# A change to a kernel

A Trainium2 kernel in Tile for eight cores. Each change is traced through the code before it is run; then its result is given, and at the end why.

## The inputs

From the reference program:

~~~python
D_MODEL = 1024
BATCH = 1
SEQ = 512
DEPTH = 1
CHUNK = 64
RET_HEADS = 8
RET_QK_DIM = 64
RET_V_DIM = 128
DSA_HEADS = 8
DSA_HEAD_DIM = 64
DSA_KV_LATENT = 128
IDX_HEADS = 8
IDX_DIM = 64
IDX_TOPK = 256
Q_BLOCK = 128
N_BUCKETS = 32
MAX_DISTANCE = 128
N_GROUPS = 4
EXPERTS_PER_GROUP = 4
N_EXPERTS = N_GROUPS * EXPERTS_PER_GROUP
EXPERT_FF = 256
EXPERT_TOPK = 2
MOE_BLOCK = 4096
ROPE_BASE = 10000.0
NORM_EPS = 1e-6
GN_EPS = 1e-5
IN_SPLITS = (RET_HEADS * RET_QK_DIM, RET_HEADS * RET_QK_DIM, RET_HEADS * RET_V_DIM, RET_HEADS * RET_V_DIM,
             DSA_HEADS * DSA_HEAD_DIM, DSA_KV_LATENT, IDX_HEADS * IDX_DIM, IDX_DIM, IDX_HEADS)
D_IN = sum(IN_SPLITS)
kernel_name = "chunk_causal_retention_dsa_hmoe_block"
_drawn_inputs = setup_float32
def setup_float32(seed: int = 0) -> dict:
    key = jax.random.key(0)
    ks = jax.random.split(key, 24)
    f = jnp.float32
    L, D = DEPTH, D_MODEL
    RV = RET_HEADS * RET_V_DIM
    DV = DSA_HEADS * DSA_HEAD_DIM
    def nrm(k, shape, scale):
        return jax.random.normal(k, shape, f) * scale
    def gain(k, shape):
        return 1.0 + 0.05 * jax.random.normal(k, shape, f)
    return {
        "x": nrm(ks[0], (BATCH, SEQ, D), 1.0),
        "c": nrm(ks[1], (BATCH, D), 1.0),
        "w_ada": nrm(ks[2], (L, D, 6 * D), 0.5 * D ** -0.5),
        "b_ada": nrm(ks[3], (L, 6 * D), 0.01),
        "norm_mix_g": gain(ks[4], (L, D)),
        "w_in": nrm(ks[5], (L, D, D_IN), D ** -0.5),
        "ret_gn_g": gain(ks[6], (L, RV)),
        "dsa_kv_norm_g": gain(ks[7], (L, DSA_KV_LATENT)),
        "w_dsa_kv_up": nrm(ks[8], (L, DSA_KV_LATENT, 2 * DSA_HEAD_DIM), DSA_KV_LATENT ** -0.5),
        "rel_bias": nrm(ks[9], (N_BUCKETS, DSA_HEADS), 0.5),
        "w_ret_out": nrm(ks[10], (L, RV, D), RV ** -0.5),
        "w_dsa_out": nrm(ks[11], (L, DV, D), DV ** -0.5),
        "w_gate": nrm(ks[12], (L, D, 2 * D), D ** -0.5),
        "b_gate": nrm(ks[13], (L, 2 * D), 0.01),
        "w_o": nrm(ks[14], (L, D, D), D ** -0.5),
        "norm_ffn_g": gain(ks[15], (L, D)),
        "w_group_router": nrm(ks[16], (L, D, N_GROUPS), D ** -0.5),
        "b_group_router": nrm(ks[17], (L, N_GROUPS), 0.01),
        "w_expert_router": nrm(ks[18], (L, D, N_EXPERTS), D ** -0.5),
        "b_expert_router": nrm(ks[19], (L, N_EXPERTS), 0.01),
        "w_exp_gate": nrm(ks[20], (L, N_EXPERTS, D, EXPERT_FF), D ** -0.5),
        "w_exp_up": nrm(ks[21], (L, N_EXPERTS, D, EXPERT_FF), D ** -0.5),
        "w_exp_down": nrm(ks[22], (L, N_EXPERTS, EXPERT_FF, D), EXPERT_FF ** -0.5),
        "norm_final_g": gain(ks[23], (D,)),
    }
def setup_float32(seed=0):
    import zlib
    import numpy as np
    out = dict(_drawn_inputs(seed))
    spreads = {}
    factors = {'b_ada': 4.94,
     'norm_mix_g': 3.725,
     'ret_gn_g': 8.0,
     'dsa_kv_norm_g': 8.0,
     'rel_bias': 4.734,
     'b_gate': 8.0,
     'norm_ffn_g': 3.402,
     'b_group_router': 8.0,
     'b_expert_router': 35.953}
    for name, (base, spread) in spreads.items():
        noise = np.random.default_rng([zlib.crc32(name.encode()), seed]).standard_normal(out[name].shape)
        drawn = base * np.exp(spread * noise) if base else spread * noise
        out[name] = __import__('jax').numpy.asarray(drawn.astype(out[name].dtype))
    for name, factor in factors.items():
        out[name] = (out[name] * factor).astype(out[name].dtype)
    return out
def setup_inputs():
    return {k: jnp.asarray(v).astype(jnp.bfloat16) for k, v in setup_float32(0).items()}
~~~

## The kernel

This version passes the check below. Parts that the changes do not touch are left out, as marked.

~~~python
import math
import ml_dtypes
import numpy as np
import concourse.bass as bass
from concourse import mybir
AF = mybir.ActivationFunctionType
ALU = mybir.AluOpType
AX = mybir.AxisListType
BF = mybir.dt.bfloat16
F16 = mybir.dt.float16
F32 = mybir.dt.float32
I16 = mybir.dt.int16
ALL = [list(range(8))]
RING = ("core_a", "core_b", "hbm")
NEG = -30000.0
NBIAS = 584
ROUNDS = 4
LEVELS = 5 ** ROUNDS
def input_shard_spec():
    return {
        "c": (None, RING),
        "w_ada": (None, RING, None),
        "w_gate": (None, None, RING),
        "b_gate": (None, RING),
        "ret_gn_g": (None, RING),
        "w_exp_gate": (None, RING, None, None),
        "w_exp_up": (None, RING, None, None),
        "w_exp_down": (None, RING, None, None),
    }
def _rel_bucket(rel):
    n = np.abs(rel)
    nf = np.maximum(n, 1).astype(np.float32)
    large = 8 + (np.log(nf / np.float32(8)) / np.float32(math.log(128 / 8)) * np.float32(8)).astype(np.int32)
    large = np.minimum(large, 15)
    return (rel > 0).astype(np.int32) * 16 + np.where(n < 8, n, large)
def _tables():
# ... lines 37 to 39 left out
    E = np.zeros((128, 4, 128))
# ... lines 41 to 68 left out
        sg = -1.0 if d < 32 else 1.0
# ... lines 70 to 74 left out
    cos, sin = np.tile(np.cos(ang), (2, 1)), np.tile(np.sin(ang), (2, 1))
# ... lines 76 to 84 left out
    t["iota"] = np.tile(np.arange(8), (128, 1))
# ... lines 86 to 91 left out
    order = ["ones", "hm", "hq", "iota", "adm", "Em", "neg0", "perm", "rs", "cen"]
# ... lines 93 to 103 left out
        lg = np.log(1.0 - 2.0 ** (-5.0 - h))
# ... lines 105 to 113 left out
    gsel = np.zeros((8, 16, 256))
# ... lines 115 to 119 left out
SHARE = dict(
    rl="C8", wa2="C8", w2="C8", ys="D8", wvgg="D8", wa1="G4", hfg="I4", wA="E20", wo="E20", wdo="B8",
    P="G4", hid="G4", sl="H4", PT="I4", hb="I4", sd="H4",
    hf="f2a", u32="f2a", mixa="f2a", hgf="f2b", xn="f2b", mixb="f2b", t1="f2a", t2x="f2b", hot="hg", ysum0="f2a", ysum1="f2b", u2f="f2c", junk="f2c", vf="f2c", vm="f2d", xoT="f2g", Ef="f2e", gb="f2e",
)
def kernel(tc, ins, outs):
    nc = tc.nc
    V, S, G, T, SP = nc.vector, nc.scalar, nc.gpsimd, nc.tensor, nc.sync
# ... lines 128 to 133 left out
    gsel_d = nc.inline_tensor(gsel_np, name="gsel_tbl")
    coef_d = nc.inline_tensor(coef_np, name="coef_tbl")
    scr = nc.dram_tensor("bias_scr", [8, NBIAS], BF)
# ... lines 137 to 139 left out
    wada = ins["w_ada"].rearrange("l p d -> (l p) d")
    win = ins["w_in"].rearrange("l (k p) d -> p (l k) d", p=128)
    from contextlib import ExitStack
    with ExitStack() as es:
        sb = es.enter_context(tc.sbuf_pool(name="sb", bufs=1))
        pp = es.enter_context(tc.psum_pool(name="pp", bufs=4))
        def st(shape, dt, name):
            return sb.tile(shape, dt, name=name, tag=SHARE.get(name, name))
        def ps(shape, name, dt=F32, tag="ps"):
            return pp.tile(shape, dt, name=name, tag=tag)
        m1 = st([128, 16], F32, "m1"); m1g = st([128, 8, 16], F32, "m1g")
        m2 = st([128, 32], F32, "m2"); m2g = st([128, 8, 32], F32, "m2g")
        dq_s = st([128, 8, 64], F16, "dq_s"); dq_r = st([128, 8, 64], F16, "dq_r")
        ikx = st([128, 64], F32, "ikx"); ikg = st([128, 8, 64], F32, "ikg")
        lax = st([128, 64], F16, "lax"); lag = st([128, 8, 64], F16, "lag")
        uo = st([128, 2, 8, 64], F16, "uo"); uG = st([128, 8, 8, 64], F16, "uG")
        rt_s = st([128, 8, 64], F16, "rt_s"); rt_r = st([128, 8, 64], F16, "rt_r")
        gt_s = st([128, 8, 2, 64], F16, "gt_s"); gt_r = st([128, 8, 2, 64], F16, "gt_r")
        rbs = st([128, 64], F32, "rbs"); rbg = st([128, 8, 64], F32, "rbg")
        u2 = [st([128, 4, 64], BF, f"u2{i}") for i in range(2)]; ug = [st([128, 8, 4, 64], BF, f"ug{i}") for i in range(2)]
        gT = st([16, 64], F16, "gT"); gTg = st([16, 8, 64], F16, "gTg")
        PCS = ((0, 4), (4, 7), (7, 8))
        yr = [st([128, 8, b - a, 64], BF, f"yr{i}") for i, (a, b) in enumerate(PCS)]
        os_ = st([64, 1024], BF, "os_"); w13 = st([128, 2, 2, 8, 256], BF, "w13")
        og = w13[0:64].rearrange("p a b k f -> p (a b k f)").rearrange("p (r d) -> p r d", r=8)
        cc = es.enter_context(tc.collective(
            replica_groups=ALL,
            shared_outs=[t[:] for t in (m1g, m2g, ikg, lag, uG, rt_r, dq_r, gt_r, ug[0], ug[1], rbg, gTg, yr[0], yr[1], yr[2])] + [og],
            sems=17))
        sems = list(cc.sems)
        def gather(dst, src, i):
            inc = cc.remote_dma_broadcast_einops(dst, src, remote_sem=sems[i], repeat="R p f -> S p R f")
            cc.wait_inc(sems[i], inc, acquire=[dst])
        def a2a(dst, src, i):
            inc = cc.remote_dma_broadcast_einops(dst, src, remote_sem=sems[i], rearrange="R p S f -> S p R f")
            cc.wait_inc(sems[i], inc, acquire=[dst])
        def gate(ap):
            G.memset(ap, 0.0)
        es.enter_context(tc.manual_schedule())
# ... lines 179 to 185 left out
        crow = st([1, 128], BF, "crow")
        SP.dma_start(crow[:], ins["c"][:, :])
        S.dma_start(identb[:], idb_d[:, :])
        for nm_, r0, n in (("b_ada", 32, 48), ("norm_mix_g", 8, 8), ("norm_ffn_g", 16, 8), ("b_gate", 80, 2), ("ret_gn_g", 82, 1), ("dsa_kv_norm_g", 83, 1)):
# ... lines 190 to 193 left out
        pid = SP.partition_id()
# ... lines 195 to 204 left out
        SP.dma_start(blob[:, :nc2], blob_d[:, :nc2])
        def C(nm_):
            a, n = cols[nm_]
            return blob[:, a:a + n]
# ... lines 209 to 224 left out
        mhalf = st([128, 8], F32, "mhalf")
# ... lines 226 to 232 left out
        V.memset(lo[:], 0.0)
        def heat(n):
            wps = ps([128, 256], "wps", tag="lg")
            for _ in range(n):
                T.matmul(wps[:], warm[:, 0:128], warm[:], start=True, stop=True)
# ... lines 238 to 274 left out
        ident = st([128, 128], F16, "ident")
# ... lines 276 to 288 left out
        for a in (1, 0):
            ks = slice(4 * a, 4 * a + 4)
            V.tensor_tensor(xn[:, ks], xoT[:, ks], rb[:].unsqueeze(1).to_broadcast([128, 4, 64]), op=ALU.mult)
        def modu(eng, ks, n):
            eng.tensor_tensor(u32[:, ks], xn[:, ks], gs1[:, ks].unsqueeze(2).to_broadcast([128, n, 64]), op=ALU.mult)
            eng.tensor_tensor(u32[:, ks], u32[:, ks], mod1[:, 0, ks].unsqueeze(2).to_broadcast([128, n, 64]), op=ALU.add)
        def lohalf(eng, ks):
            eng.tensor_tensor(uo[:, 1, ks], u32[:, ks], uo[:, 0, ks], op=ALU.subtract)
        ka, kb, kc = slice(0, 4), slice(4, 6), slice(6, 8)
# ... lines 298 to 301 left out
        for ks in (kc, ka, kb):
# ... lines 303 to 313 left out
        gate(blob[0:1, nc2:nc2 + 2])
        def loadw(dst, src, nk, wid):
            for k in range(nk):
                for c in range(0, wid, 512):
                    SP.dma_start(dst[:, k, c:c + 512], src[:, k, c:c + 512])
# ... lines 319 to 340 left out
            up = ps([8, b - a], f"up{a}", tag="lg")
# ... lines 342 to 348 left out
        wg = wvgg[:, :, 2:4].rearrange("p k a b -> p k (a b)")
# ... lines 350 to 372 left out
        def spm(t):
            W = 128 * (t + 1)
            sp_ = ps([128, W], f"sp{t}", tag="lg")
            T.matmul(sp_[:], iqbd[:, t].rearrange("p a b c -> p (a b c)"), ikf[:, 0:2 * (t + 1)], start=True, stop=True)
            if t % 2:
                S.activation(rl[:, t, :W], sp_[:], AF.Relu)
            else:
                V.tensor_scalar(rl[:, t, :W], sp_[:], 0.0, None, op0=ALU.max)
        def scm(t):
            W = 128 * (t + 1)
            T.matmul(scp[:, :W], wsel[:, t].rearrange("p a b c -> p (a b c)"), rl[:, t, :W], start=(t == 3), stop=(t == 1))
# ... lines 384 to 443 left out
        E = C("Em")
        def uk(k):
            return uG[:, :, k]
        bgh = st([128, 2], F32, "bgh")
# ... lines 448 to 485 left out
        wrt = st([128, 8, 20], BF, "wrt")
# ... lines 487 to 492 left out
        dvp = ps([128, 4, 128], "dvp")
# ... lines 494 to 511 left out
        for par in range(2):
            pr = slice(par * 64, par * 64 + 64)
            S.copy(dqbd[pr, :, par], dq_r[pr].rearrange("p (m a) (t q) -> p a t m q", a=2, t=4)[:, par])
        gp_ = ps([128, 512], "gp_", tag="lg")
        for k in range(4):
            T.matmul(gp_[:], wvg[:, k, 1], uk(k), start=(k == 0), stop=False)
        sd = st([128, 4, 512], F16, "sd")
        for t in range(4):
            W = 512 - 128 * t
            rsp = ps([128, W], f"rsp{t}")
            T.matmul(rsp[:], qkT[1][:, t * 128:(t + 1) * 128], qkT[0][:, t * 128:], start=True, stop=True)
            S.copy(sd[:, t, :W], rsp[:])
            G.tensor_tensor(sd[:, t, 0:128], sd[:, t, 0:128], cs[:, 1024:1152], op=ALU.mult)
            if t == 2:
                for k in range(4, 8):
                    T.matmul(gp_[:], wvg[:, k, 1], uk(k), start=False, stop=(k == 7))
        for n in (2, 3):
            G.tensor_scalar(rv[:, n, 0:4 - n], rv[:, 0, 0:4 - n], gam[:, n:n + 1], None, op0=ALU.mult)
        S.activation(rv[:, 1, 0:3], rvp[:, 0:3], AF.Copy, scale=gam[:, 1:2])
        gth = st([128, 512], F16, "gth"); gf = st([128, 512], F16, "gf")
        S.activation(gth[:], gp_[:], AF.Tanh, scale=0.5)
        S.activation(gf[:], gp_[:], AF.Copy, scale=gnh[:])
        v2 = st([128, 4, 128], F16, "v2")
        S.copy(v2[:], dvp[:])
        lgs = {}
        for t in (3, 2, 1, 0):
            W = 128 * (t + 1)
            lg = ps([128, W], f"lg{t}", tag="lg")
            T.matmul(lg[:], dqbd[:, t].rearrange("p a b c -> p (a b c)"), dkT[:, :W], start=True, stop=False)
            T.matmul(lg[:], C("perm"), ush[:, 384 - 128 * t:384 - 128 * t + W], start=False, stop=False)
            if t == 0:
                T.matmul(lg[:], E[:, 0:128], C("neg0"), start=False, stop=True)
            lgs[t] = lg
            if t == 1:
                for t2_ in (3, 2, 1):
                    T.matmul(lgs[t2_][:], E[:, t2_ * 128:(t2_ + 1) * 128], msk[:, :128 * (t2_ + 1)], start=False, stop=True)
        rop = ps([128, 4, 128], "rop")
        for m in range(4):
            for t in range(m + 1):
                T.matmul(rop[:, m], sd[:, t, (m - t) * 128:(m - t + 1) * 128], rv[:, m - t, t], start=(t == 0), stop=(t == m))
        rsum = st([128, 4], F32, "rsum"); rjk = st([128, 128], BF, "rjk"); rmu = st([128, 2, 4], F32, "rmu")
        for m in range(4):
            S.activation(rjk[:], rop[:, m], AF.Square, accum_out=rsum[:, m:m + 1])
        G.tensor_scalar(rmu[:, 0], rsum[:], 1.0 / 128, 1e-5, op0=ALU.mult, op1=ALU.add)
        G.tensor_tensor(rmu[:, 1], rmu[:, 0], mhalf[:, 0:4], op=ALU.pow)
        gg0 = ps([128, 8, 64], "gg0")
        for k in range(8):
            T.matmul(gg0[:], wg[:, k, 0:128], uk(k), start=(k == 0), stop=(k == 7))
        P = st([128, 4, 512], F16, "P")
        nm = st([128, 4], F32, "nm"); sm = st([128, 4], F32, "sm"); ri = st([128, 4], F32, "ri")
        dgr = st([128, 4, 128], F16, "dgr")
        PT = st([128, 4, 4, 128], F16, "PT")
        rdg = st([128, 4, 128], F16, "rdg")
        onp = ps([128, 512], "onp")
        order = (3, 2, 1, 0)
        def rden(t):
            V.reciprocal(ri[:, t:t + 1], sm[:, t:t + 1])
            V.tensor_scalar(dgr[:, t], ident[:], ri[:, t:t + 1], None, op0=ALU.mult)
        on = st([128, 4, 128], F16, "on")
        for t in order:
            W = 128 * (t + 1)
            V.tensor_reduce(nm[:, t:t + 1], lgs[t][:], axis=AX.X, op=ALU.max, negate=True)
            S.activation(P[:, t, :W], lgs[t][:], AF.Exp, bias=nm[:, t:t + 1], accum_out=sm[:, t:t + 1])
            if t == 3:
                S.copy(on[:], rop[:])
        sg = st([128, 512], F16, "sg")
        V.scalar_tensor_tensor(sg[:], gth[:], 1.0, gf[:], op0=ALU.add, op1=ALU.mult)
        op_ = ps([128, 4, 2, 4, 16], "op_")
        ptps = {}
        def trp(t):
            ptps[t] = ps([128, t + 1, 128], f"ptp{t}", tag="lg")
            for k in range(t + 1):
                T.matmul(ptps[t][:, k], P[:, t, k * 128:(k + 1) * 128], dgr[:, t], start=True, stop=True)
        def ptc(t):
            (S.copy if t in (3, 1) else V.tensor_copy)(PT[:, t, 0:t + 1], ptps[t][:])
        def pv(t):
            for k in range(t + 1):
                T.matmul(op_[:, t].rearrange("p a b c -> p (a b c)"), v2[:, k], PT[:, t, k], start=(k == 0), stop=(k == t))
        rden(3)
        for m in range(4):
            V.tensor_scalar(rdg[:, m], ident[:], rmu[:, 1, m:m + 1], None, op0=ALU.mult)
        rden(2)
        trp(3)
        for m in range(4):
            T.matmul(onp[:, m * 128:(m + 1) * 128], on[:, m], rdg[:, m], start=True, stop=True)
        ptc(3)
        V.tensor_tensor(rt_s[:].rearrange("p c (j i) -> p j c i", j=8), onp[:].rearrange("p (j c i) -> p j c i", j=8, c=8),
                        sg[:].rearrange("p (c j i) -> p j c i", j=8, c=8), op=ALU.mult)
        a2a(rt_r[:], rt_s[:], 4)
        rden(1)
        rden(0)
        trp(2)
        ptc(2)
        S.activation(gt_s[:, :, 0], gg0[:], AF.Tanh, bias=bgh[:, 0:1], scale=0.5)
        gg1 = ps([128, 8, 64], "gg1")
        for k in range(8):
            T.matmul(gg1[:], wg[:, k, 128:256], uk(k), start=(k == 0), stop=(k == 7))
            if k == 3:
                trp(1)
                trp(0)
                ptc(1)
                ptc(0)
        S.activation(gt_s[:, :, 1], gg1[:], AF.Tanh, bias=bgh[:, 1:2], scale=0.5)
        a2a(gt_r[:].rearrange("p r m q -> p r (m q)"), gt_s[:].rearrange("p r m q -> p r (m q)"), 5)
        for t in order:
            pv(t)
        mps2 = ps([128, 32, 2], "mps2")
        for m in range(32):
            T.matmul(mps2[:, m], wa2[:, m * 128:(m + 1) * 128], scT[:], start=True, stop=True)
        odT = st([128, 4, 4, 16], F16, "odT")
        for par in range(2):
            pr = slice(par * 64, par * 64 + 64)
            S.copy(odT[pr].rearrange("p m t q -> p t m q"), op_[pr, :, par])
        m2t = st([128, 32, 2], F32, "m2t")
        S.copy(m2t[:], mps2[:])
        G.tensor_tensor(m2[:], m2t[:, :, 0], m2t[:, :, 1], op=ALU.add)
        gather(m2g[:], m2[:], 6)
        ydp = ps([128, 8, 64], "ydp")
        for d in range(8):
            for k in range(4):
                T.matmul(ydp[:, d], wdo[:, k, d * 128:(d + 1) * 128], odT[:, k].rearrange("p a b -> p (a b)"), start=(k == 0), stop=(k == 3))
        yrp = [ps([128, 4, 64], f"yrp{i}") for i in range(2)]
        for d in range(8):
            for k in range(8):
                T.matmul(yrp[d // 4][:, d % 4], wret[:, k, d * 128:(d + 1) * 128], rt_r[:, k], start=(k == 0), stop=(k == 7))
        SP.dma_start(wrt[:, :, 0:4], ins["w_group_router"].rearrange("l (k p) d -> p (l k) d", p=128))
        SP.dma_start(wrt[:, :, 4:20], ins["w_expert_router"].rearrange("l (k p) d -> p (l k) d", p=128))
        brt = st([1, 20], BF, "brt")
        SP.dma_start(brt[:, 0:4], ins["b_group_router"][:, :])
        SP.dma_start(brt[:, 4:20], ins["b_expert_router"][:, :])
        gsel = st([16, 256], F16, "gsel")
        SP.dma_start(gsel[:], gsel_d[bass.ds(pid, 1)].rearrange("o b m -> b (o m)"))
        w1, w3 = w13[:, 0], w13[:, 1]
        gfin = st([64, 1024], BF, "gfin")
        gfa = ins["norm_final_g"][:]
        w2 = st([128, 2, 2, 1024], BF, "w2")
        for e in range(2):
            for a, b in ((0, 2), (2, 4), (4, 6), (6, 8)):
                SP.dma_start(w1[:, e, a:b], ins["w_exp_gate"][0, e].rearrange("(k p) f -> p k f", p=128)[:, a:b])
            for a, b in ((0, 2), (2, 4), (4, 6), (6, 8)):
                SP.dma_start(w3[:, e, a:b], ins["w_exp_up"][0, e].rearrange("(k p) f -> p k f", p=128)[:, a:b])
        gv = gt_r[:].rearrange("p r m q -> p (r m) q")
        mixa = st([128, 8, 64], F32, "mixa")
        mixb = st([128, 8, 64], F32, "mixb")
        mix = st([128, 8, 64], F16, "mix")
        V.scalar_tensor_tensor(mixb[:], gv[:, 8:16], 1.0, ydp[:], op0=ALU.add, op1=ALU.mult)
        for a in range(2):
            ks = slice(4 * a, 4 * a + 4)
            V.scalar_tensor_tensor(mixa[:, ks], gv[:, ks], 1.0, yrp[a][:], op0=ALU.add, op1=ALU.mult)
            V.tensor_tensor(mix[:, ks], mixa[:, ks], mixb[:, ks], op=ALU.add)
        aop = [ps([128, 4, 64], f"aop{i}") for i in range(2)]
        for a in range(2):
# ... lines 664 to 667 left out
        m2f = mod2[:].rearrange("p s k -> p (s k)")
        V.tensor_reduce(m2f, m2g[:].rearrange("p r m -> p m r"), axis=AX.X, op=ALU.add)
        V.tensor_tensor(m2f, m2f, vT[:, 48:80], op=ALU.add)
        g1h = st([128, 8], F32, "g1h")
        V.tensor_scalar(g1h[:], mod2[:, 0], 0.5, None, op0=ALU.mult)
        gs2 = st([128, 8], F32, "gs2")
        V.scalar_tensor_tensor(gs2[:], mod2[:, 2], 1.0, vT[:, 16:24], op0=ALU.add, op1=ALU.mult)
        shf = st([128, 8], F16, "shf")
        V.tensor_copy(shf[:], mod2[:, 1])
        cpp = ps([128, 8, 64], "cpp")
        cst = st([128, 8], F32, "cst")
        def cterm(e):
            for i in range(4 * e, 4 * e + 4):
                for k in range(8):
                    T.matmul(cpp[:, i], (w1, w3)[i % 2][:, e, k, (i // 2 % 2) * 128:(i // 2 % 2 + 1) * 128], shf[:, k:k + 1].to_broadcast([128, 64]), start=(k == 0), stop=(k == 7))
        h = st([128, 8, 64], F32, "h")
        sq = st([128, 8, 64], BF, "sq")
        hg = st([128, 8, 64], F32, "hg")
        sp2 = ps([64, 1], "ssp2")
        for a in range(2):
            ks = slice(4 * a, 4 * a + 4)
            for k in range(4 * a, 4 * a + 4):
                V.scalar_tensor_tensor(h[:, k], aop[a][:, k - 4 * a], g1h[:, k:k + 1], xoT[:, k], op0=ALU.mult, op1=ALU.add)
            S.activation(sq[:, ks], h[:, ks], AF.Square)
            V.tensor_tensor(u2[a][:], h[:, ks], gs2[:, ks].unsqueeze(2).to_broadcast([128, 4, 64]), op=ALU.mult)
            gather(ug[a][:].rearrange("p r k q -> p r (k q)"), u2[a][:].rearrange("p k q -> p (k q)"), 7 + 5 * a)
            if not a:
                cterm(0)
            for k in range(4 * a, 4 * a + 4):
                T.matmul(sp2[:], sq[:, k], C("ones")[:, 0:1], start=(k == 0), stop=(k == 7))
        gate(w2[0:1, 0, 0, 0:2])
        for e in range(2):
            for f in range(2):
                for a in (0, 512):
                    SP.dma_start(w2[:, e, f, a:a + 512], ins["w_exp_down"][0, e, f * 128:(f + 1) * 128, a:a + 512])
        SP.dma_start(gfin[:], bass.AP(tensor=gfa.tensor, offset=0, ap=[[0, 64], [1, 1024]]))
        V.tensor_tensor(hg[:], h[:], gs2[:].unsqueeze(2).to_broadcast([128, 8, 64]), op=ALU.mult)
        mse = st([64, 2], F32, "mse")
        S.activation(mse[:, 0:1], sp2[:], AF.Copy, bias=1e-6, scale=1.0 / 1024)
        G.tensor_tensor(mse[:, 1:2], mse[:, 0:1], mhalf[0:64, 0:1], op=ALU.pow)
        dgx = st([64, 64], F32, "dgx")
        V.tensor_scalar(dgx[:], identf[0:64, 0:64], mse[:, 1:2], None, op0=ALU.mult)
        heat(6)
        rbx = ps([128, 64], "rbx")
        T.matmul(rbx[:], onesf[0:64, :], dgx[:], start=True, stop=True)
        S.copy(rbs[:], rbx[:])
        gather(rbg[:], rbs[:], 16)
        rbf = rbg[:].rearrange("p r q -> p (r q)")
        u2f = st([128, 8, 64], F32, "u2f")
        V.tensor_tensor(hg[:], hg[:], rbx[:].unsqueeze(1).to_broadcast([128, 8, 64]), op=ALU.mult)
        V.tensor_tensor(u2f[:], hg[:], mod2[:, 1].unsqueeze(2).to_broadcast([128, 8, 64]), op=ALU.add)
        g2d = st([128, 8, 128], F16, "g2d")
        h16 = st([128, 8, 64], F16, "h16")
        wrf = st([128, 8, 20], F32, "wrf")
        G.tensor_copy(wrf[:], wrt[:])
        brf = st([1, 20], F32, "brf")
        G.tensor_copy(brf[:], brt[:])
        G.tensor_copy(h16[:], h[:])
        hps = [ps([64, (b - a) * 128], f"hps{i}") for i, (a, b) in enumerate(PCS)]
        hid = st([128, 4, 512], BF, "hid")
        gb = st([128, 2, 512], BF, "gb")
        sl = st([128, 4, 512], BF, "sl")
        hb = st([128, 4, 512], BF, "hb")
        gts = st([64, 16], F16, "gts")
        def router():
            rp_ = ps([64, 20], "rp_")
            for k in range(8):
                T.matmul(rp_[:], u2f[:, k], wrf[:, k], start=(k == 0), stop=False)
            T.matmul(rp_[:], onesf[0:1, 0:64], brf[:], start=False, stop=True)
            gl = st([64, 20], F32, "gl")
            V.tensor_copy(gl[:], rp_[:])
            gmx = st([64, 1], F32, "gmx")
            V.tensor_reduce(gmx[:], gl[:, 0:4], axis=AX.X, op=ALU.max, negate=True)
            ge = st([64, 4], F32, "ge"); gse = st([64, 1], F32, "gse"); gpr = st([64, 1], F32, "gpr")
            S.activation(ge[:], gl[:, 0:4], AF.Exp, bias=gmx[:], accum_out=gse[:])
            gm = st([64, 4], F32, "gm")
            V.tensor_scalar(gm[:], gl[:, 0:4], gmx[:], 0.0, op0=ALU.add, op1=ALU.is_lt)
            el = st([64, 4, 4], F32, "el")
            V.scalar_tensor_tensor(el[:], gm[:].unsqueeze(2).to_broadcast([64, 4, 4]), -1e30, gl[:, 4:20].rearrange("p (a b) -> p a b", a=4), op0=ALU.mult, op1=ALU.add)
            t8 = st([64, 8], F32, "t8")
            V.max(t8[:], el[:].rearrange("p a b -> p (a b)"))
            nv1 = st([64, 1], F32, "nv1")
            V.tensor_scalar(nv1[:], t8[:, 0:1], -1.0, None, op0=ALU.mult)
            ee = st([64, 16], F32, "ee")
            S.activation(ee[:], el[:].rearrange("p a b -> p (a b)"), AF.Exp, bias=nv1[:])
            ew = st([64, 16], F32, "ew"); es1 = st([64, 1], F32, "es1")
            V.scalar_tensor_tensor(ew[:], el[:].rearrange("p a b -> p (a b)"), t8[:, 1:2], ee[:], op0=ALU.is_ge, op1=ALU.mult, accum_out=es1[:])
            V.tensor_tensor(gpr[:], es1[:], gse[:], op=ALU.mult)
            V.reciprocal(gpr[:], gpr[:])
            V.tensor_scalar(gts[:], ew[:], gpr[:], None, op0=ALU.mult)
        pabs = {}
        def mm(i, w, ks):
            e, f = i // 2, i % 2
            if 0 in ks:
                pabs[i, w] = ps([128, 512], f"p{w}{i}", tag="lg")
            for k in ks:
                T.matmul(pabs[i, w][:], (w1, w3)[w][:, e, k, f * 128:(f + 1) * 128], ug[k // 4][:, :, k % 4], start=(k == 0), stop=(k == 7))
        S.copy(cst[:, 0:4], cpp[:, 0:4, 0])
        t1 = st([128, 512], F32, "t1"); t2x = st([128, 512], F32, "t2x")
        for k in range(8):
            G.tensor_scalar(g2d[:, k], ident[:], mod2[:, 3, k:k + 1], None, op0=ALU.mult)
        for ks in (range(0, 4), range(4, 8)):
            for i in range(2):
                for w in range(2):
                    mm(i, w, ks)
            if ks[0] == 0:
                router()
            else:
                cterm(1)
                S.copy(cst[:, 4:8], cpp[:, 4:8, 0])
        for i in range(4):
            e = i // 2
            if i >= 2:
                for w in range(2):
                    mm(i, w, range(8))
            V.tensor_tensor(t1[:], pabs[i, 0][:], rbf, op=ALU.mult)
            S.activation(sl[:, i], t1[:], AF.Silu, bias=cst[:, 2 * i:2 * i + 1])
            V.tensor_tensor(t2x[:], pabs[i, 1][:], rbf, op=ALU.mult)
            V.scalar_tensor_tensor(hb[:, i], t2x[:], cst[:, 2 * i + 1:2 * i + 2], sl[:, i], op0=ALU.add, op1=ALU.mult)
            if i == 0:
                gtp = ps([16, 64], "gtp", F16)
                T.transpose(gtp[:], gts[:], ident[0:64, 0:64])
                V.tensor_copy(gT[:], gtp[:])
                gather(gTg[:], gT[:], 8)
            if i == 2:
                for e2 in range(2):
                    gbp = ps([128, 512], f"gbp{e2}")
                    T.matmul(gbp[:], gsel[:, e2 * 128:(e2 + 1) * 128], gTg[:].rearrange("p r q -> p (r q)"), start=True, stop=True)
                    S.copy(gb[:, e2], gbp[:])
                for j in range(2):
                    V.tensor_tensor(hid[:, j], hb[:, j], gb[:, 0], op=ALU.mult)
            if i >= 2:
                V.tensor_tensor(hid[:, i], hb[:, i], gb[:, 1], op=ALU.mult)
        for i, (a, b) in enumerate(PCS):
            for k in range(a, b):
                T.matmul(hps[i][:, (k - a) * 128:(k - a + 1) * 128], h16[:, k], ident[:], start=(k == a), stop=False)
        yst = st([128, 4096], BF, "ys")
        yps = {}
        def ymm(d, f):
            T.matmul(yps[d][:].rearrange("p a b -> p (a b)"), w2[:, f // 2, f % 2, d * 128:(d + 1) * 128], hid[:, f], start=(f == 0), stop=(f == 3))
        for i, (a, b) in enumerate(PCS):
            yv = yst[:, 512 * a:512 * b].rearrange("p (r k q) -> p r k q", r=8, q=64)
            for d in range(a, b):
                if d == 0:
                    for d2 in range(2):
                        yps[d2] = ps([128, 8, 64], f"yp{d2}", tag="lg")
                        for f in range(3):
                            ymm(d2, f)
                elif d > 1:
                    yps[d] = ps([128, 8, 64], f"yp{d}", tag="lg")
                    for f in range(3):
                        ymm(d, f)
                ymm(d, 3)
                yp = yps[d]
                if d in (3, 6, 7):
                    S.copy(yv[:, 0:4, d - a], yp[:, 0:4])
                    V.tensor_copy(yv[:, 4:8, d - a], yp[:, 4:8])
                else:
                    (V.tensor_copy if d % 2 else S.copy)(yv[:, :, d - a], yp[:])
            a2a(yr[i][:].rearrange("p r k q -> p r (k q)"), yst[:, 512 * a:512 * b].rearrange("p (r f) -> p r f", r=8), (9, 10, 11)[i])
        hfg = st([64, 1024], F32, "hfg")
        sj = st([64, 512], BF, "sj")
        fs = st([64, 5], F32, "fs")
        for i, (a, b) in enumerate(PCS):
            nr = 8
            src = yr[i]
            if i < 2:
                nr = 4
                src = st([128, 4, b - a, 64], F16, f"ysum{i}")
                V.tensor_tensor(src[:], yr[i][:, 0:4], yr[i][:, 4:8], op=ALU.add)
            for k in range(a, b):
                for r in range(nr):
                    T.matmul(hps[i][:, (k - a) * 128:(k - a + 1) * 128], src[:, r, k - a], g2d[:, k], start=False, stop=(k == b - 1 and r == nr - 1))
            n = (b - a) * 128
            S.activation(sj[:, :n], hps[i][:], AF.Square, scale=1.0 / 32, accum_out=fs[:, i:i + 1])
            V.tensor_tensor(hfg[:, a * 128:b * 128], hps[i][:], gfin[:, a * 128:b * 128], op=ALU.mult)
            if i == 1:
                G.tensor_scalar(fs[:, 3:4], fs[:, 0:1], fs[:, 1:2], 1e-6, op0=ALU.add, op1=ALU.add)
        G.tensor_tensor(fs[:, 2:3], fs[:, 2:3], fs[:, 3:4], op=ALU.add)
        G.tensor_tensor(fs[:, 4:5], fs[:, 2:3], mhalf[0:64, 0:1], op=ALU.pow)
        S.activation(os_[:, 0:384], hfg[:, 0:384], AF.Copy, scale=fs[:, 4:5])
        V.tensor_scalar(os_[:, 384:1024], hfg[:, 384:1024], fs[:, 4:5], None, op0=ALU.mult)
        oj = out2.rearrange("(j c i) d -> j i c d", j=8, c=8)
        for a in range(2):
            gather(og[32 * a:32 * a + 32], os_[32 * a:32 * a + 32, :], 14 + a)
            for j in range(4 * a, 4 * a + 4):
                (SP, S)[j % 2].dma_start(oj[j], og[j * 8:j * 8 + 8])
~~~

## The check

Each version is built for the chip and then run in the instruction-level simulator with its race detector on. The run must end, and the outputs must be finite and agree with the reference within bounds. A version can fail by a data race, a semaphore race, a deadlock, NaN or inf, wrong values, a read of memory that it has not written, or a refusal by the build. The simulator fills memory that was never written with NaN and refuses most reads of bytes that still belong to an earlier tile. Tile gives a tile its slot at its first write; tiles of one tag take their slots in the order in which the code first writes them, while other ready work may be reordered; a deadlock over slots is found when the kernel is built. The race detector takes semaphore waits and drains, with what follows from them, as order. Queue order serves between TensorE's matmuls and transposes, except in the row-tile case below; on another engine it does not order a compute instruction's write after an earlier compute instruction's read, whatever the distance. It also counts as data races, when nothing orders them, two engines on one PSUM bank and 32-partition quadrant, reads included; two matmuls from different row tiles of one tiling mode into one bank and quadrant; and two Pool instructions in which different Q7 cores both read or both write the same 16 partitions, the cores being counted from each operand's start partition. A wait on an engine's compute instruction covers its earlier compute instructions. Most reads of SBUF or PSUM bytes last written under another tensor's name are refused, padding included.

## Change 1, to the kernel above

~~~diff
--- before.py
+++ after.py
@@ -158,14 +158,14 @@
         rbs = st([128, 64], F32, "rbs"); rbg = st([128, 8, 64], F32, "rbg")
         u2 = [st([128, 4, 64], BF, f"u2{i}") for i in range(2)]; ug = [st([128, 8, 4, 64], BF, f"ug{i}") for i in range(2)]
         gT = st([16, 64], F16, "gT"); gTg = st([16, 8, 64], F16, "gTg")
-        PCS = ((0, 4), (4, 7), (7, 8))
+        PCS = ((0, 4), (4, 6), (6, 7), (7, 8))
         yr = [st([128, 8, b - a, 64], BF, f"yr{i}") for i, (a, b) in enumerate(PCS)]
         os_ = st([64, 1024], BF, "os_"); w13 = st([128, 2, 2, 8, 256], BF, "w13")
         og = w13[0:64].rearrange("p a b k f -> p (a b k f)").rearrange("p (r d) -> p r d", r=8)
         cc = es.enter_context(tc.collective(
             replica_groups=ALL,
-            shared_outs=[t[:] for t in (m1g, m2g, ikg, lag, uG, rt_r, dq_r, gt_r, ug[0], ug[1], rbg, gTg, yr[0], yr[1], yr[2])] + [og],
-            sems=17))
+            shared_outs=[t[:] for t in (m1g, m2g, ikg, lag, uG, rt_r, dq_r, gt_r, ug[0], ug[1], rbg, gTg, *yr)] + [og],
+            sems=18))
         sems = list(cc.sems)
         def gather(dst, src, i):
             inc = cc.remote_dma_broadcast_einops(dst, src, remote_sem=sems[i], repeat="R p f -> S p R f")
@@ -532,7 +532,6 @@
         S.activation(gth[:], gp_[:], AF.Tanh, scale=0.5)
         S.activation(gf[:], gp_[:], AF.Copy, scale=gnh[:])
         v2 = st([128, 4, 128], F16, "v2")
-        S.copy(v2[:], dvp[:])
         lgs = {}
         for t in (3, 2, 1, 0):
             W = 128 * (t + 1)
@@ -550,69 +549,70 @@
             for t in range(m + 1):
                 T.matmul(rop[:, m], sd[:, t, (m - t) * 128:(m - t + 1) * 128], rv[:, m - t, t], start=(t == 0), stop=(t == m))
         rsum = st([128, 4], F32, "rsum"); rjk = st([128, 128], BF, "rjk"); rmu = st([128, 2, 4], F32, "rmu")
-        for m in range(4):
-            S.activation(rjk[:], rop[:, m], AF.Square, accum_out=rsum[:, m:m + 1])
-        G.tensor_scalar(rmu[:, 0], rsum[:], 1.0 / 128, 1e-5, op0=ALU.mult, op1=ALU.add)
-        G.tensor_tensor(rmu[:, 1], rmu[:, 0], mhalf[:, 0:4], op=ALU.pow)
-        gg0 = ps([128, 8, 64], "gg0")
-        for k in range(8):
-            T.matmul(gg0[:], wg[:, k, 0:128], uk(k), start=(k == 0), stop=(k == 7))
         P = st([128, 4, 512], F16, "P")
         nm = st([128, 4], F32, "nm"); sm = st([128, 4], F32, "sm"); ri = st([128, 4], F32, "ri")
         dgr = st([128, 4, 128], F16, "dgr")
         PT = st([128, 4, 4, 128], F16, "PT")
         rdg = st([128, 4, 128], F16, "rdg")
-        onp = ps([128, 512], "onp")
+        on = st([128, 4, 128], F16, "on")
+        sg = st([128, 512], F16, "sg")
+        ptps = {}
         order = (3, 2, 1, 0)
         def rden(t):
             V.reciprocal(ri[:, t:t + 1], sm[:, t:t + 1])
             V.tensor_scalar(dgr[:, t], ident[:], ri[:, t:t + 1], None, op0=ALU.mult)
-        on = st([128, 4, 128], F16, "on")
-        for t in order:
+        def soft(t):
             W = 128 * (t + 1)
             V.tensor_reduce(nm[:, t:t + 1], lgs[t][:], axis=AX.X, op=ALU.max, negate=True)
             S.activation(P[:, t, :W], lgs[t][:], AF.Exp, bias=nm[:, t:t + 1], accum_out=sm[:, t:t + 1])
-            if t == 3:
-                S.copy(on[:], rop[:])
-        sg = st([128, 512], F16, "sg")
-        V.scalar_tensor_tensor(sg[:], gth[:], 1.0, gf[:], op0=ALU.add, op1=ALU.mult)
-        op_ = ps([128, 4, 2, 4, 16], "op_")
-        ptps = {}
         def trp(t):
             ptps[t] = ps([128, t + 1, 128], f"ptp{t}", tag="lg")
             for k in range(t + 1):
                 T.matmul(ptps[t][:, k], P[:, t, k * 128:(k + 1) * 128], dgr[:, t], start=True, stop=True)
         def ptc(t):
             (S.copy if t in (3, 1) else V.tensor_copy)(PT[:, t, 0:t + 1], ptps[t][:])
+        soft(3)
+        S.copy(on[:], rop[:])
+        for t in (2, 1, 0):
+            soft(t)
+        S.copy(v2[:], dvp[:])
+        gg = [ps([128, 8, 64], f"gg{m}") for m in range(2)]
+        def ggm(m, ks):
+            for k in ks:
+                T.matmul(gg[m][:], wg[:, k, m * 128:(m + 1) * 128], uk(k), start=(k == 0), stop=(k == 7))
+        ggm(0, range(8))
+        for m in range(4):
+            V.scalar_tensor_tensor(rjk[:], on[:, m], 1.0, on[:, m], op0=ALU.mult, op1=ALU.mult, accum_out=rsum[:, m:m + 1])
+        G.tensor_scalar(rmu[:, 0], rsum[:], 1.0 / 128, 1e-5, op0=ALU.mult, op1=ALU.add)
+        G.tensor_tensor(rmu[:, 1], rmu[:, 0], mhalf[:, 0:4], op=ALU.pow)
+        S.activation(gt_s[:, :, 0], gg[0][:], AF.Tanh, bias=bgh[:, 0:1], scale=0.5)
+        for t in (3, 2, 1):
+            rden(t)
+        for t in (3, 2, 1):
+            trp(t)
+        ggm(1, range(2))
+        ptc(3)
+        for m in range(4):
+            V.tensor_scalar(rdg[:, m], ident[:], rmu[:, 1, m:m + 1], None, op0=ALU.mult)
+        V.scalar_tensor_tensor(sg[:], gth[:], 1.0, gf[:], op0=ALU.add, op1=ALU.mult)
+        rden(0)
+        onp = ps([128, 512], "onp")
+        for m in range(4):
+            T.matmul(onp[:, m * 128:(m + 1) * 128], on[:, m], rdg[:, m], start=True, stop=True)
+        trp(0)
+        ggm(1, range(2, 8))
+        ptc(2)
+        V.tensor_tensor(rt_s[:].rearrange("p c (j i) -> p j c i", j=8), onp[:].rearrange("p (j c i) -> p j c i", j=8, c=8),
+                        sg[:].rearrange("p (c j i) -> p j c i", j=8, c=8), op=ALU.mult)
+        a2a(rt_r[:], rt_s[:], 4)
+        ptc(1)
+        ptc(0)
+        S.activation(gt_s[:, :, 1], gg[1][:], AF.Tanh, bias=bgh[:, 1:2], scale=0.5)
+        a2a(gt_r[:].rearrange("p r m q -> p r (m q)"), gt_s[:].rearrange("p r m q -> p r (m q)"), 5)
+        op_ = ps([128, 4, 2, 4, 16], "op_")
         def pv(t):
             for k in range(t + 1):
                 T.matmul(op_[:, t].rearrange("p a b c -> p (a b c)"), v2[:, k], PT[:, t, k], start=(k == 0), stop=(k == t))
-        rden(3)
-        for m in range(4):
-            V.tensor_scalar(rdg[:, m], ident[:], rmu[:, 1, m:m + 1], None, op0=ALU.mult)
-        rden(2)
-        trp(3)
-        for m in range(4):
-            T.matmul(onp[:, m * 128:(m + 1) * 128], on[:, m], rdg[:, m], start=True, stop=True)
-        ptc(3)
-        V.tensor_tensor(rt_s[:].rearrange("p c (j i) -> p j c i", j=8), onp[:].rearrange("p (j c i) -> p j c i", j=8, c=8),
-                        sg[:].rearrange("p (c j i) -> p j c i", j=8, c=8), op=ALU.mult)
-        a2a(rt_r[:], rt_s[:], 4)
-        rden(1)
-        rden(0)
-        trp(2)
-        ptc(2)
-        S.activation(gt_s[:, :, 0], gg0[:], AF.Tanh, bias=bgh[:, 0:1], scale=0.5)
-        gg1 = ps([128, 8, 64], "gg1")
-        for k in range(8):
-            T.matmul(gg1[:], wg[:, k, 128:256], uk(k), start=(k == 0), stop=(k == 7))
-            if k == 3:
-                trp(1)
-                trp(0)
-                ptc(1)
-                ptc(0)
-        S.activation(gt_s[:, :, 1], gg1[:], AF.Tanh, bias=bgh[:, 1:2], scale=0.5)
-        a2a(gt_r[:].rearrange("p r m q -> p r (m q)"), gt_s[:].rearrange("p r m q -> p r (m q)"), 5)
         for t in order:
             pv(t)
         mps2 = ps([128, 32, 2], "mps2")
@@ -634,22 +634,17 @@
         for d in range(8):
             for k in range(8):
                 T.matmul(yrp[d // 4][:, d % 4], wret[:, k, d * 128:(d + 1) * 128], rt_r[:, k], start=(k == 0), stop=(k == 7))
-        SP.dma_start(wrt[:, :, 0:4], ins["w_group_router"].rearrange("l (k p) d -> p (l k) d", p=128))
-        SP.dma_start(wrt[:, :, 4:20], ins["w_expert_router"].rearrange("l (k p) d -> p (l k) d", p=128))
+        w1, w3 = w13[:, 0], w13[:, 1]
+        def load13(e):
+            for wi, nm_ in enumerate(("w_exp_gate", "w_exp_up")):
+                for a, b in ((0, 2), (2, 4), (4, 6), (6, 8)):
+                    SP.dma_start(w13[:, wi, e, a:b], ins[nm_][0, e].rearrange("(k p) f -> p k f", p=128)[:, a:b])
+        load13(0)
         brt = st([1, 20], BF, "brt")
-        SP.dma_start(brt[:, 0:4], ins["b_group_router"][:, :])
-        SP.dma_start(brt[:, 4:20], ins["b_expert_router"][:, :])
         gsel = st([16, 256], F16, "gsel")
-        SP.dma_start(gsel[:], gsel_d[bass.ds(pid, 1)].rearrange("o b m -> b (o m)"))
-        w1, w3 = w13[:, 0], w13[:, 1]
         gfin = st([64, 1024], BF, "gfin")
         gfa = ins["norm_final_g"][:]
         w2 = st([128, 2, 2, 1024], BF, "w2")
-        for e in range(2):
-            for a, b in ((0, 2), (2, 4), (4, 6), (6, 8)):
-                SP.dma_start(w1[:, e, a:b], ins["w_exp_gate"][0, e].rearrange("(k p) f -> p k f", p=128)[:, a:b])
-            for a, b in ((0, 2), (2, 4), (4, 6), (6, 8)):
-                SP.dma_start(w3[:, e, a:b], ins["w_exp_up"][0, e].rearrange("(k p) f -> p k f", p=128)[:, a:b])
         gv = gt_r[:].rearrange("p r m q -> p (r m) q")
         mixa = st([128, 8, 64], F32, "mixa")
         mixb = st([128, 8, 64], F32, "mixb")
@@ -679,7 +674,7 @@
         def cterm(e):
             for i in range(4 * e, 4 * e + 4):
                 for k in range(8):
-                    T.matmul(cpp[:, i], (w1, w3)[i % 2][:, e, k, (i // 2 % 2) * 128:(i // 2 % 2 + 1) * 128], shf[:, k:k + 1].to_broadcast([128, 64]), start=(k == 0), stop=(k == 7))
+                    T.matmul(cpp[:, i, 0:64 - 62 * e], (w1, w3)[i % 2][:, e, k, (i // 2 % 2) * 128:(i // 2 % 2 + 1) * 128], shf[:, k:k + 1].to_broadcast([128, 64 - 62 * e]), start=(k == 0), stop=(k == 7))
         h = st([128, 8, 64], F32, "h")
         sq = st([128, 8, 64], BF, "sq")
         hg = st([128, 8, 64], F32, "hg")
@@ -695,7 +690,13 @@
                 cterm(0)
             for k in range(4 * a, 4 * a + 4):
                 T.matmul(sp2[:], sq[:, k], C("ones")[:, 0:1], start=(k == 0), stop=(k == 7))
-        gate(w2[0:1, 0, 0, 0:2])
+        gate(w13[0:1, 0, 1, 0, 0:2])
+        load13(1)
+        SP.dma_start(wrt[:, :, 0:4], ins["w_group_router"].rearrange("l (k p) d -> p (l k) d", p=128))
+        SP.dma_start(wrt[:, :, 4:20], ins["w_expert_router"].rearrange("l (k p) d -> p (l k) d", p=128))
+        SP.dma_start(brt[:, 0:4], ins["b_group_router"][:, :])
+        SP.dma_start(brt[:, 4:20], ins["b_expert_router"][:, :])
+        SP.dma_start(gsel[:], gsel_d[bass.ds(pid, 1)].rearrange("o b m -> b (o m)"))
         for e in range(2):
             for f in range(2):
                 for a in (0, 512):
@@ -723,7 +724,6 @@
         brf = st([1, 20], F32, "brf")
         G.tensor_copy(brf[:], brt[:])
         G.tensor_copy(h16[:], h[:])
-        hps = [ps([64, (b - a) * 128], f"hps{i}") for i, (a, b) in enumerate(PCS)]
         hid = st([128, 4, 512], BF, "hid")
         gb = st([128, 2, 512], BF, "gb")
         sl = st([128, 4, 512], BF, "sl")
@@ -770,13 +770,12 @@
             for i in range(2):
                 for w in range(2):
                     mm(i, w, ks)
-            if ks[0] == 0:
-                router()
-            else:
+        router()
+        for i in range(4):
+            e = i // 2
+            if i == 2:
                 cterm(1)
                 S.copy(cst[:, 4:8], cpp[:, 4:8, 0])
-        for i in range(4):
-            e = i // 2
             if i >= 2:
                 for w in range(2):
                     mm(i, w, range(8))
@@ -798,43 +797,45 @@
                     V.tensor_tensor(hid[:, j], hb[:, j], gb[:, 0], op=ALU.mult)
             if i >= 2:
                 V.tensor_tensor(hid[:, i], hb[:, i], gb[:, 1], op=ALU.mult)
-        for i, (a, b) in enumerate(PCS):
-            for k in range(a, b):
-                T.matmul(hps[i][:, (k - a) * 128:(k - a + 1) * 128], h16[:, k], ident[:], start=(k == a), stop=False)
         yst = st([128, 4096], BF, "ys")
         yps = {}
-        def ymm(d, f):
-            T.matmul(yps[d][:].rearrange("p a b -> p (a b)"), w2[:, f // 2, f % 2, d * 128:(d + 1) * 128], hid[:, f], start=(f == 0), stop=(f == 3))
+        def ymm(d, f, hv=None):
+            rhs = hid[:, f] if hv is None else hid[:, f, hv * 256:hv * 256 + 256]
+            T.matmul(yps[d, hv][:].rearrange("p a b -> p (a b)"), w2[:, f // 2, f % 2, d * 128:(d + 1) * 128], rhs, start=(f == 0), stop=(f == 3))
+        ysum = st([128, 4, 4, 64], F16, "ysum0")
         for i, (a, b) in enumerate(PCS):
             yv = yst[:, 512 * a:512 * b].rearrange("p (r k q) -> p r k q", r=8, q=64)
             for d in range(a, b):
                 if d == 0:
                     for d2 in range(2):
-                        yps[d2] = ps([128, 8, 64], f"yp{d2}", tag="lg")
+                        yps[d2, None] = ps([128, 8, 64], f"yp{d2}", tag="lg")
                         for f in range(3):
                             ymm(d2, f)
+                elif d == 7:
+                    V.tensor_tensor(ysum[:], yr[0][:, 0:4], yr[0][:, 4:8], op=ALU.add)
+                    for hv in range(2):
+                        yps[d, hv] = ps([128, 4, 64], f"yp{d}{hv}", tag="lg")
+                        for f in range(4):
+                            ymm(d, f, hv)
+                        (V.tensor_copy, S.copy)[hv](yv[:, 4 * hv:4 * hv + 4, 0], yps[d, hv][:])
+                    continue
                 elif d > 1:
-                    yps[d] = ps([128, 8, 64], f"yp{d}", tag="lg")
+                    yps[d, None] = ps([128, 8, 64], f"yp{d}", tag="lg")
                     for f in range(3):
                         ymm(d, f)
                 ymm(d, 3)
-                yp = yps[d]
-                if d in (3, 6, 7):
-                    S.copy(yv[:, 0:4, d - a], yp[:, 0:4])
-                    V.tensor_copy(yv[:, 4:8, d - a], yp[:, 4:8])
-                else:
-                    (V.tensor_copy if d % 2 else S.copy)(yv[:, :, d - a], yp[:])
-            a2a(yr[i][:].rearrange("p r k q -> p r (k q)"), yst[:, 512 * a:512 * b].rearrange("p (r f) -> p r f", r=8), (9, 10, 11)[i])
+                (V.tensor_copy if d % 2 else S.copy)(yv[:, :, d - a], yps[d, None][:])
+            a2a(yr[i][:].rearrange("p r k q -> p r (k q)"), yst[:, 512 * a:512 * b].rearrange("p (r f) -> p r f", r=8), (9, 10, 11, 17)[i])
         hfg = st([64, 1024], F32, "hfg")
         sj = st([64, 512], BF, "sj")
-        fs = st([64, 5], F32, "fs")
+        fs = st([64, 6], F32, "fs")
+        hps = []
         for i, (a, b) in enumerate(PCS):
-            nr = 8
-            src = yr[i]
-            if i < 2:
-                nr = 4
-                src = st([128, 4, b - a, 64], F16, f"ysum{i}")
-                V.tensor_tensor(src[:], yr[i][:, 0:4], yr[i][:, 4:8], op=ALU.add)
+            hps.append(ps([64, (b - a) * 128], f"hps{i}"))
+            for k in range(a, b):
+                T.matmul(hps[i][:, (k - a) * 128:(k - a + 1) * 128], h16[:, k], ident[:], start=(k == a), stop=False)
+        for i, (a, b) in enumerate(PCS):
+            src, nr = (ysum, 4) if i == 0 else (yr[i], 8)
             for k in range(a, b):
                 for r in range(nr):
                     T.matmul(hps[i][:, (k - a) * 128:(k - a + 1) * 128], src[:, r, k - a], g2d[:, k], start=False, stop=(k == b - 1 and r == nr - 1))
@@ -842,11 +843,13 @@
             S.activation(sj[:, :n], hps[i][:], AF.Square, scale=1.0 / 32, accum_out=fs[:, i:i + 1])
             V.tensor_tensor(hfg[:, a * 128:b * 128], hps[i][:], gfin[:, a * 128:b * 128], op=ALU.mult)
             if i == 1:
-                G.tensor_scalar(fs[:, 3:4], fs[:, 0:1], fs[:, 1:2], 1e-6, op0=ALU.add, op1=ALU.add)
-        G.tensor_tensor(fs[:, 2:3], fs[:, 2:3], fs[:, 3:4], op=ALU.add)
-        G.tensor_tensor(fs[:, 4:5], fs[:, 2:3], mhalf[0:64, 0:1], op=ALU.pow)
-        S.activation(os_[:, 0:384], hfg[:, 0:384], AF.Copy, scale=fs[:, 4:5])
-        V.tensor_scalar(os_[:, 384:1024], hfg[:, 384:1024], fs[:, 4:5], None, op0=ALU.mult)
+                G.tensor_scalar(fs[:, 4:5], fs[:, 0:1], fs[:, 1:2], 1e-6, op0=ALU.add, op1=ALU.add)
+            elif i == 2:
+                G.tensor_tensor(fs[:, 4:5], fs[:, 4:5], fs[:, 2:3], op=ALU.add)
+        G.tensor_tensor(fs[:, 3:4], fs[:, 3:4], fs[:, 4:5], op=ALU.add)
+        G.tensor_tensor(fs[:, 5:6], fs[:, 3:4], mhalf[0:64, 0:1], op=ALU.pow)
+        S.activation(os_[:, 0:384], hfg[:, 0:384], AF.Copy, scale=fs[:, 5:6])
+        V.tensor_scalar(os_[:, 384:1024], hfg[:, 384:1024], fs[:, 5:6], None, op0=ALU.mult)
         oj = out2.rearrange("(j c i) d -> j i c d", j=8, c=8)
         for a in range(2):
             gather(og[32 * a:32 * a + 32], os_[32 * a:32 * a + 32, :], 14 + a)
~~~

### Trace

**Step 1. The diff in order.**
- PCS becomes four pieces of 4, 2, 1 and 1. `yr` gets four tiles, `shared_outs` takes `*yr`, and sems goes 17 to 18.
- `S.copy(v2[:], dvp[:])` moves behind the four softmax steps.
- The attention block is reordered: `rsum` comes from `on` on VectorE, `gg` is a list, and `ggm(1)` is split 0..1 and 2..7 around `onp` and `trp(0)`. Tags are "ps" and "lg".
- `load13(0)` stays put. `load13(1)` and the `wrt`, `brt` and `gsel` loads move behind a gate on `w13`, and the `w2` gate goes.
- `cterm(1)` narrows to 2 columns and moves to i == 2; `router()` follows all eight k of `mm`.
- `hps` moves behind the y loop. d == 7 is split in halves, `ysum` is added inside that loop, and the pieces with i >= 1 use `yr[i]` directly.
- `fs` grows to 6 columns.

**Step 2. Semaphores and pieces.** Printed indices are 4 to 12 and 14 to 16, plus 17 through `(9, 10, 11, 17)[i]`. With `sems=18` the last legal index is 17. Each of the four `yr` pieces has its own semaphore, so no wait can be met by another piece's increments. Sizes: `yst[:, 512*a:512*b]` gives 2048, 1024, 512 and 512 columns, and with r=8 and q=64 that is k = 4, 2, 1, 1, matching `yr[i]`. Per-partition bytes of `yr` stay 8·8·64·2 = 8192 in total.

**Step 3. Does the late `v2` copy starve the "ps" slots?** The tag has four. `dvp` holds one through `rsp0..3`, as it did before, because the old copy also followed those. The printed `rvp` read, `S.activation(rv[:, 1, 0:3], rvp[:, 0:3], ...)`, precedes `rop`. `rop` and `gg[0]` then take freed slots while `dvp` is held. `gg[1]` and `onp` follow. `rop` is freed by `S.copy(on[:], rop[:])` and `dvp` by the `v2` copy. Both need only `soft`, whose `lg` matmuls stand earlier on TensorE. `op_` comes fifth, after those releases. No cycle appears.

**Step 4. "lg" slots.** `lg3..lg0` fill four. `trp(3)`, `trp(2)`, `trp(1)` each need a bank freed by an Exp, and all four Exps are written before any `trp`. `trp(0)` takes the last one. The VectorE order is four reduces, four squares, `rden` 3, 2, 1, `rdg`, `sg`, `rden(0)`, `ptc(2)`, the `rt_s` product, `ptc(0)`. TensorE waits on `rdg`, `rdg` on `rmu` from GpSimd, and that on the squares, all earlier on VectorE. The chain is acyclic.

**Step 5. Is the interleaved `gg[1]` group safe?** `ggm(1, range(2))` opens with start at k == 0, then `onp` and `ptp0` matmuls run, then k = 2..7 with stop at 7. The Trainium skill's PSUM page says a first matmul clears the written bits of its own 2 KiB bank only. `gg[1]`, `onp` and `ptp0` are live together in different slots, and each slot is a bank, so the partial sum keeps its bits.

**Step 6. The new square.** `V.scalar_tensor_tensor(rjk[:], on[:, m], 1.0, on[:, m], ..., accum_out=rsum[:, m:m + 1])` has two SBUF inputs, both from partition 0, so no different-quadrant pair arises. The accumulator is fp32, and the result is the sum of squares of 128 values as before. It now uses the F16 rounding of `rop`, a relative change near 2^-11. `on` is written in full by `S.copy(on[:], rop[:])` before this read.

**Step 7. Weight loads.** `load13(0)` writes `w13[:, 0..1, 0]`, which `cterm(0)` and `mm` for i = 0, 1 read. `load13(1)` writes `w13[:, 0..1, 1]`; its readers `cterm(1)` and `mm` for i = 2, 3 come later in the text. The gate touches `w13[0:1, 0, 1, 0, 0:2]`, inside the first DMA of `load13(1)`, so that DMA overwrites the zeros after the memset. `w2` without a gate still needs slot C8 from `wa2`, whose last printed reads are the `mps2` matmuls; the tile release supplies that wait, and the eight DMAs cover all of `w2`. `wrt`, `brt` and `gsel` are written ahead of their printed readers `wrf`, `brf` and `gbp`. Lines 487 to 492 are left out, so an earlier reader of `wrt` there cannot be checked.

**Step 8. Can a remote `og` write hit `w13` too early?** `og` aliases partitions 0..63 of `w13`. A sender's `os_` needs `hps` finished, hence all four `yr` pieces from this core. The piece for d = 7 needs `hid[:, 3]`, which needs `mm(3, w)` and `cst[:, 4:8]`, hence `cterm(1)`. Every read of `w13` therefore precedes the message that lets a peer write.

**Step 9. `cpp` and the MoE loop.** For e = 1 the output is `cpp[:, i, 0:2]` and the moving operand is broadcast to [128, 2]; the shapes agree. The copy reads column 0 only, which is written. Starts for i = 4..7 clear bank bits, but groups 0..3 are already closed and no later matmul adds to them. `cpp` holds one "ps" slot to i == 2, beside `rp_` and `gtp`, so three remain. `mm` for i = 0, 1 holds four "lg" banks. `mm(2, w)` waits on the i = 0 products on VectorE, which need `rbf` and the router, neither behind `mm(2)`. The `gtp` transpose comes before it on TensorE. `cst[:, 4:8]` is copied before Silu of i = 2.

**Step 10. The y loop.** At d = 0, `yp0` and `yp1` open with f = 0..2, then f = 3 closes 0. At d = 1, f = 3 closes 1. At d = 4, a new bank is opened and f = 0..3 all run. At d = 7, two tiles of 256 columns read `hid[:, f, 0:256]` and `[256:512]`, which are r = 0..3 and 4..7, matching `yv[:, 4*hv:4*hv+4, 0]`. The two halves have separate banks, so VectorE reading one does not collide with TensorE writing the other.

**Step 11. Can the `ysum` add block for ever?** VectorE waits there for `yr[0]` from every core. Each core's piece 0 depends on d = 0..3 copies, all earlier on VectorE and ScalarE, so no core's send lies behind its own wait. `ysum` lies in f2a, last held by `t1`, whose final read is the i = 3 Silu; `hid` leads through that to the y matmuls. Its 2048 bytes equal those of `t1`.

**Step 12. The tail.** Four `hps` tiles need all four "ps" slots; `cpp`, `gtp`, `gbp0` and `gbp1` are read out earlier. Each opens with start at k == a; other columns find clear bits and overwrite, then the y matmuls add. For i = 1..3, `yr[i]` with 8 rows in BF against F16 `g2d` is the operand pair formerly used for the last piece. `fs`: column 4 is fs0 + fs1 + 1e-6, then + fs2; column 3 is then fs3 + fs4, and its power goes to column 5, which both scalings read.

**Step 13. Weighing.** No fault follows from the printed lines. The riskiest new access is the `ysum` read of `yr[0]` inside the loop, closed by the `cc.wait_inc(sems[i], inc, acquire=[dst])` of piece 0. The slot order around `dvp`, `gg` and `onp` is next, closed by the `on` and `v2` copies. The forecast is a pass, with some doubt left for the unseen lines.

Verdict before the run: it passes the check (chance of passing: 82 in 100).

### Result

The version passed the check.

## Why change 1 passed

A near version was refused by the build:

~~~text
AssertionError: scalar_tensor_tensor: in0 and in1 cannot both be in PSUM; an instruction reads at most one non-scalar input from PSUM (copy one to SBUF first)
~~~

From that version to this one:

~~~diff
--- before.py
+++ after.py
@@ -573,5 +573,7 @@
             (S.copy if t in (3, 1) else V.tensor_copy)(PT[:, t, 0:t + 1], ptps[t][:])
         soft(3)
-        soft(2)
+        S.copy(on[:], rop[:])
+        for t in (2, 1, 0):
+            soft(t)
         S.copy(v2[:], dvp[:])
         gg = [ps([128, 8, 64], f"gg{m}") for m in range(2)]
@@ -581,10 +583,7 @@
         ggm(0, range(8))
         for m in range(4):
-            V.scalar_tensor_tensor(rjk[:], rop[:, m], 1.0, rop[:, m], op0=ALU.mult, op1=ALU.mult, accum_out=rsum[:, m:m + 1])
-        S.copy(on[:], rop[:])
+            V.scalar_tensor_tensor(rjk[:], on[:, m], 1.0, on[:, m], op0=ALU.mult, op1=ALU.mult, accum_out=rsum[:, m:m + 1])
         G.tensor_scalar(rmu[:, 0], rsum[:], 1.0 / 128, 1e-5, op0=ALU.mult, op1=ALU.add)
         G.tensor_tensor(rmu[:, 1], rmu[:, 0], mhalf[:, 0:4], op=ALU.pow)
-        soft(1)
-        soft(0)
         S.activation(gt_s[:, :, 0], gg[0][:], AF.Tanh, bias=bgh[:, 0:1], scale=0.5)
         for t in (3, 2, 1):
~~~

The easiest place to break was the sum of squares moved from ScalarE to VectorE. The old `S.activation(rjk[:], rop[:, m], AF.Square, ...)` read `rop` in PSUM once. A product on VectorE needs the same data as two tensor inputs. The change writes `V.scalar_tensor_tensor(rjk[:], on[:, m], 1.0, on[:, m], ...)`, and `on` is an F16 tile of the SBUF pool `sb`, filled by `S.copy(on[:], rop[:])` right after `soft(3)`, ahead of the squares. The copy therefore supplies both operands, and the later `onp` matmuls use it too.

The near version had `rop[:, m]` as both inputs and copied `on` only afterwards. The build refused it: "in0 and in1 cannot both be in PSUM". That rule comes from the message, and the Trainium skill's PSUM page agrees: a VectorE instruction may take at most one tensor input from PSUM, and trn2 reads a second as zeros without an error. What the near version would do on a chip was not run.

The near version also held `soft(1)` and `soft(0)` back until after the squares. The message names only the operands, so that order is not what it refused.

The trace in hindsight. The forecast was right. Step 6 decided it, by placing both inputs in SBUF. It tested quadrants and rounding but did not state the limit of one PSUM input, so the real risk was closed only in part.

Step 3 is false in two places. "`op_` comes fifth": with `dvp` counted, the order is `dvp`, `rop`, `gg[0]`, `gg[1]`, `onp`, `op_`, so `onp` is fifth and `op_` sixth. "Both need only `soft`": the copies also need the TensorE matmuls that write `rop` and `dvp`.

The pass settles the doubts over slots, the `ysum` read and semaphore 17 for the simulator. Step 7 left lines 487 to 492 open, and the pass closes that for the simulator too.

To carry over. When a ScalarE square of a PSUM tile becomes a VectorE product of the tile with itself, check that at most one tensor input is in PSUM and that an SBUF copy is written before the product.
